# A change to a kernel

A Trainium2 kernel in raw Bass. Each change is traced through the code before it is run; then its result is given, and at the end why.

## The inputs

From the reference program:

~~~python
D_MODEL = 1024
BATCH = 1
SEQ = 256
DEPTH = 2
MLA_HEADS = 8
MLA_Q_LORA = 256
MLA_KV_LORA = 128
MLA_NOPE = 64
MLA_ROPE = 32
MLA_V = 64
MLA_WIDTH = MLA_HEADS * MLA_V
DIFF_HEADS = 4
DIFF_HEAD_DIM = 64
DIFF_WIDTH = DIFF_HEADS * 2 * DIFF_HEAD_DIM
DIFF_ROT = DIFF_HEAD_DIM // 4
ROPE_THETA = 500000.0
Q_BLOCK = 128
DEEPNORM_ALPHA = (2 * DEPTH) ** 0.25
DEEPNORM_BETA = (8 * DEPTH) ** -0.25
LN_EPS = 1e-5
RMS_EPS = 1e-6
IN_SPLITS = (MLA_Q_LORA, MLA_KV_LORA, MLA_ROPE, MLA_WIDTH,
             DIFF_WIDTH, DIFF_WIDTH, DIFF_WIDTH, DIFF_WIDTH, 2 * D_MODEL)
IN_COLS = sum(IN_SPLITS)
GRID_W = 64
CTX_LEN = 256
N_MIXERS = 2
N_HEADS = 16
N_KV_HEADS = 4
HEAD_DIM = 64
GROUP = N_HEADS // N_KV_HEADS
Q_WIDTH = N_HEADS * HEAD_DIM
KV_WIDTH = N_KV_HEADS * HEAD_DIM
WINDOW = 128
BLOCK = 128
SPAN = BLOCK + 2 * WINDOW
ROPE_BASE = 10000.0
AXIS_DIM = HEAD_DIM // 2
FOURIER_GROUPS = 4
FOURIER_GROUP_CH = D_MODEL // FOURIER_GROUPS
D_FF = 2816
N_MOD = 9
NEG_INF = -1e30
def setup_inputs(seed=0):
    out = dict(first_inputs(seed))
    for name, value in second_inputs(seed + 1).items():
        if name != "x":
            out[name + "_2"] = value
    return out
def setup_inputs(seed=0):
    import zlib
    import numpy as np
    out = dict(_drawn_inputs(seed))
    spreads = {}
    factors = {'g_q': 8.0,
     'w_q_up': 3.138,
     'g_kv': 8.0,
     'w_kv_up': 2.707,
     'diff_lambda': 3.002,
     'g_diff': 8.0,
     'w_branch_a': 2.687,
     'b_merge': 8.0,
     'mod_b_2': 4.091,
     'attn_bqkv_2': 8.0,
     'attn_sink_2': 8.0}
    for name, (base, spread) in spreads.items():
        noise = np.random.default_rng([zlib.crc32(name.encode()), seed]).standard_normal(out[name].shape)
        drawn = base * np.exp(spread * noise) if base else spread * noise
        out[name] = __import__('jax').numpy.asarray(drawn.astype(out[name].dtype))
    for name, factor in factors.items():
        out[name] = (out[name] * factor).astype(out[name].dtype)
    return out
~~~

## The kernel

This version passes the check below. Parts that the changes do not touch are left out, as marked.

~~~python
import math
from contextlib import ExitStack, contextmanager
import numpy as np
import concourse.bass as bass
from concourse import mybir
F32 = mybir.dt.float32
F32R = mybir.dt.float32r
ACT = mybir.ActivationFunctionType
ALU = mybir.AluOpType
AX = mybir.AxisListType
P = 128
TOK = 256
NT = TOK // P
D = 1024
KD = D // P
LAYERS = 2
Q_LORA, KV_LORA, ROPE = 256, 128, 32
HEADS, NOPE, DV = 8, 64, 64
QK = NOPE + ROPE
DHEADS, DD = 4, 64
DROT = DD // 4
LOW = Q_LORA + KV_LORA + ROPE
# ... lines 23 to 28 left out
LN_EPS, RMS_EPS, DIFF_EPS = 1e-5, 1e-6, 1e-5
# ... lines 30 to 34 left out
FF = 2816
FC = 256
N_FC = FF // FC
KF = FF // P
N_MOD = 9
MOD_COLS = N_MOD * KD
MOD_CHUNKS = N_MOD * D // 512
# ... lines 42 to 52 stand in the diff
N_GATES = 7
MOD_KEPT = 3 * D // 512
KEPT_EARLY = 2
ACC = ["acc0", "acc1", "acc2", "acc3"]
TURN = ["turn0", "turn1"]
SCORE = ["score0", "score1"]
# ... lines 59 to 65 left out
class Counts:
    def __init__(self):
        self.value, self.steps = {}, {}
    def next(self, name, n=1):
        self.value[name] = self.value.get(name, 0) + n
        self.steps[name] = self.steps.get(name, 0) + n
        return self.value[name]
# ... lines 73 to 75 left out
    def loop(self, eng, times, per):
        before, steps = dict(self.value), dict(self.steps)
        with eng.Fori(0, times) as turn:
            for name, n in per.items():
                self.value[name] = before.get(name, 0) + turn * n
            yield turn
            made = {k: v - steps.get(k, 0) for k, v in self.steps.items() if v != steps.get(k, 0)}
            assert made == {k: v for k, v in per.items() if v}, f"the loop's body makes {made}, not {per}"
# ... lines 84 to 92 stand in the diff
        def sb(name, shape, dt=F32):
            return scope[0].enter_context(nc.sbuf_tensor(name, shape, dt))
        def sem(name):
# ... lines 96 to 104 stand in the diff
        mod_raw = sb("mod_raw", [P, MOD_RING, 2, 512])
        mod_run = sb("mod_run", [P, 512])
# ... lines 107 to 112 left out
        mod_lat = sb("mod_lat", [P, LAYERS, MOD_COLS])
        mod_ctx = sb("mod_ctx", [P, MOD_COLS])
# ... lines 115 to 127 left out
        eps = sb("eps", [P, 1])
# ... lines 129 to 135 left out
        first = ExitStack()
        scope[0] = first
        low = sb("low", [P, NT, LOW])
# ... lines 139 to 146 left out
        low_sq = sb("low_sq", [P, 4])
# ... lines 148 to 152 left out
        diff_sq = sb("diff_sq", [P, DHEADS * NT])
# ... lines 154 to 159 left out
        probs = work[:, 0:2048].rearrange("p (s n) -> p s n", s=4)
# ... lines 161 to 165 left out
        rot = turned[:, 0:2, 0:HEADS * ROPE]
        second = ExitStack()
        scope[0] = second
# ... lines 169 to 174 left out
        scope[0] = ffn_scope
# ... lines 176 to 182 left out
        scope[0] = att_scope
# ... lines 184 to 187 left out
        scope[0] = ctx_scope
# ... lines 189 to 191 left out
        scope[0] = att_scope
# ... lines 193 to 202 left out
        scope[0] = second
# ... lines 204 to 215 left out
        moved = {b: sem(b + "_moved") for b in BANKS}
        raw_in = [sem(f"raw_in{s}") for s in range(RAW_SLOTS)]
        hi_ready = sem("hi_ready")
        lo_ready = sem("lo_ready")
        piece_done = sem("piece_done")
# ... lines 221 to 227 left out
        x_ready = sem("x_ready")
# ... lines 229 to 234 left out
        low_var = sem("low_var")
        low_std = sem("low_std")
# ... lines 237 to 244 left out
        diff_var = sem("diff_var")
        diff_std = sem("diff_std")
# ... lines 247 to 259 left out
        silu_done = sem("silu_done")
# ... lines 261 to 273 left out
        def _(sp):
            c = Counts()
            slot_at = [0]
            sp.dma_start(x[:], a["x"][0].rearrange("(t p) d -> p t d", p=P)).then_inc(x_in, 16)
            sp.dma_start(ident[:], a["ident"]).then_inc(x_in, 16)
            sp.dma_start(modb_rows, a["mod_b_2"].rearrange("l (v p) -> v l p", p=P)).then_inc(small_in, 16)
            sp.dma_start(lam_rows, a["diff_lambda"].rearrange("l a d -> (l a d)").partition_broadcast(P)).then_inc(small_in, 16)
            sp.dma_start(sink[:], a["attn_sink_2"][0].partition_broadcast(P)).then_inc(small_in, 16)
# ... lines 282 to 285 left out
                (G_KV, 2, a["g_kv"]),
                (G_DIFF, 2, a["g_diff"]),
# ... lines 288 to 296 stand in the diff
                half = dst.shape[1] // 2
                for rows in (slice(0, half), slice(half, 2 * half)):
                    sp.dma_start(dst[:, rows, :], src[:, rows, :]).then_inc(raw_in[s], 16)
            def halves(src, n=512):
# ... lines 301 to 305 left out
            w_ba = a["w_branch_a"].rearrange("l (k p) n -> l p k n", p=P)
            w_bb = a["w_branch_b"].rearrange("l (k p) n -> l p k n", p=P)
# ... lines 308 to 318 stand in the diff
                for k in range(2):
                    load(two(384), w_q[l, :, k])
                for n in range(2):
                    load(two(256), w_kv[l, :, 2 * n:2 * n + 2])
# ... lines 323 to 331 left out
            def ffn(l, j):
                def up(at):
                    for k in (0, 4):
                        s = slot()
                        dst = raw[:, s, :].rearrange("p (k h n) -> p k h n", k=4, h=2)
                        for h in range(2):
                            sp.dma_start(dst[:, :, h, :], w_up[l, j, :, k:k + 4, h, at]).then_inc(raw_in[s], 16)
# ... lines 339 to 348 stand in the diff
                    down(slice(k, k + 2))
            def square(w):
                w = w.rearrange("l (k p) n -> l p k n", p=P)
                for n in range(2):
                    halves(w[0, :, :, n * 512:n * 512 + 512])
# ... lines 354 to 362 left out
            for t in range(NT):
                sp.wait_ge(x_ready, NT * 4 * LAYERS + t + 1)
                sp.dma_start(out[0, t * P:t * P + P, :], x[:, t, :]).then_inc(out_done, 16)
            sp.wait_ge(out_done, 16 * NT)
        @block.gpsimd
        def _(pool):
# ... lines 369 to 372 left out
            def mod_load(l, at):
                for i in range(4):
                    s = i % MOD_RING
                    pool.wait_ge(mod_step, 2 * c.next("mod load"))
                    pool.dma_start(mod_raw[:, s, :, :], w_mod[l, :, 2 * i:2 * i + 2, at]).then_inc(mod_in[s], 16)
# ... lines 378 to 383 left out
            def gate_load(mod, j, stored):
# ... lines 385 to 387 left out
                pool.dma_start(gate_vectors[n].rearrange("(k p) -> p k", p=P), mod[:, v:v + KD], allow_slow_non_contiguous=True).then_inc(gate_out, 16)
# ... lines 389 to 401 left out
            pool.wait_ge(x_ready, c.next("x", 2))
# ... lines 403 to 407 left out
            pool.wait_ge(x_ready, c.next("x", 2))
# ... lines 409 to 414 left out
            for u in range(AH // 2):
# ... lines 416 to 418 left out
                nc.gpsimd.tensor_tensor(xT_lo[:, u, :], att_out[:, u % 2, :], xT_hi[:, u, :].bitcast(F32), ALU.subtract).then_inc(out_split, 1)
            pool.wait_ge(x_ready, c.next("x", 2))
# ... lines 421 to 425 left out
            pool.wait_ge(x_ready, c.next("x", 2))
# ... lines 427 to 429 left out
            pool.wait_ge(x_ready, c.next("x", 2))
            norm_rows(a["ln_g_2"][1, 1], a["ln_b_2"][1, 1])
            gate_load(mod_lat[:, 1, :], 1, LAYERS + 3)
            pool.wait_ge(x_ready, c.next("x", 2))
            norm_rows(a["ln_g_2"][1, 2], a["ln_b_2"][1, 2])
            gate_load(mod_lat[:, 1, :], 2, LAYERS + 4)
        @block.tensor
        def _(pe):
            c = Counts()
            piece_at, turn_at = [0], [0]
# ... lines 440 to 446 stand in the diff
            def landed(*names):
                for b in names:
# ... lines 449 to 475 left out
            def x_tile():
                pe.wait_ge(x_ready, c.next("x"))
            def turn_tile(t):
                x_tile()
                after = []
                for half in range(2):
                    b = turn_bank(2 * t + half)
                    dst = take(b)
                    for k in range(4):
                        m = nc.tensor.transpose(dst[:, k * P:k * P + P], x[:, t, (4 * half + k) * P:(4 * half + k + 1) * P], ident[:])
                    m.then_inc(full[b], 1)
                    after.append((b, c.now(b) + 1))
                return after
            def project_first(banks, kept):
# ... lines 490 to 492 left out
                for t in range(NT):
                    dst = take(banks[t])
                    for i in range(4):
                        if t == 0:
                            if i == 2:
                                after.append(turn_tile(1))
                            slots.append(piece())
# ... lines 500 to 502 left out
                        s = slots[i]
# ... lines 504 to 510 stand in the diff
            def project_by_tile(banks):
                dst = [take(b) for b in banks]
                slots = []
                for t in range(NT):
                    for i in range(4):
                        if t == 0:
                            slots.append(piece())
                        s = slots[i]
# ... lines 519 to 525 stand in the diff
                    if t == 0:
                        m.then_inc(first_done, 1)
            def project(banks, pieces, k0=0, n=512, after=None, xh=xT_hi, xl=xT_lo, ready=None):
                dst = [take(b) for b in banks]
                for i in range(pieces):
# ... lines 531 to 533 left out
                    if ready:
                        ready(i)
                    s = piece()
                    for t in range(NT):
# ... lines 538 to 544 stand in the diff
                pe.wait_ge(mod_step, c.next("mod", 8) + 2 * MOD_RING)
                dst = take("score1")
# ... lines 547 to 550 left out
                m.then_inc(full["score1"], 1)
            def kept_sums(first, last):
                if first == 0:
                    pe.wait_ge(mod_step, c.next("mod", 8 * MOD_KEPT) + 2 * MOD_RING)
# ... lines 555 to 557 left out
                        m = nc.tensor.matmul(bank["score1"][:, 4 * i + j:4 * i + j + 1], mod_kept[:, i, j * P:j * P + P], ones[:, 0:1],
                                             start=True, stop=True)
                if last == MOD_KEPT:
                    m.then_inc(full["score1"], 1)
# ... lines 562 to 565 left out
            for l in range(LAYERS):
                m = nc.tensor.transpose(dst[:, l * MOD_COLS:(l + 1) * MOD_COLS], modb_rows[:, l, :],
                                        ident[0:MOD_COLS, 0:MOD_COLS])
            m.then_inc(full[b], 1)
# ... lines 570 to 578 stand in the diff
                    for tiles in (range(2), range(2, 3)):
# ... lines 580 to 596 left out
                for k in range(2):
                    for half in range(2):
# ... lines 599 to 605 stand in the diff
                    if n % 2 == 0:
                        dst += [take(b) for b in ACC[n:n + 2]]
                    s = piece()
# ... lines 609 to 615 stand in the diff
                def turn_heads(src, width, n):
# ... lines 617 to 628 left out
                pe.wait_ge(diff_rotated, c.next("rot"))
# ... lines 630 to 660 left out
                def gate_pieces(n):
                    for i in range(gate_at[0], gate_at[0] + n):
# ... lines 663 to 665 left out
                        s = piece()
                        for t in range(NT):
# ... lines 668 to 674 stand in the diff
                head_values = lambda h: values(h, turned_in[h], lambda kt: v_a[:, kt, h * DV:h * DV + DV], DV)
                for h in range(HEADS):
                    ready = c.now(SCORE[h % 2]) + 1
                    if h + 1 < HEADS:
                        scores(h + 1)
                    gate_pieces(HEAD_PIECES[h])
                    pe.wait_ge(moved[SCORE[h % 2]], ready)
# ... lines 682 to 696 left out
                for h in range(DHEADS):
# ... lines 698 to 700 left out
                    pe.wait_ge(diff_probs, c.next("probs"))
# ... lines 702 to 713 left out
                def merged_half(g):
                    if g % 2 == 0:
                        pe.wait_ge(merged_ready, c.next("merged"))
# ... lines 717 to 721 left out
            def ffn(after, mods, then=None, kept=False, by_tile=True):
                def turn_hidden(half):
# ... lines 724 to 726 left out
                    for f in range(2):
                        for t in range(NT):
                            m = nc.tensor.transpose(dst[:, f * TOK + t * P:f * TOK + t * P + P],
                                                    hidden[:, half, t, f * P:f * P + P], ident[:])
                    m.then_inc(full[b], 1)
                    return b
                if after:
# ... lines 734 to 741 stand in the diff
                    turn_hidden(1)
                last = turn_hidden(0)
                last_at = c.now(last) + 1
                landed(*(b for b in TURN if b != last))
                dst = [take(b) for b in ACC]
# ... lines 747 to 753 stand in the diff
                        after = then()
                    s = piece()
                    for t in range(NT):
                        m = down(k, s, t)
                    m.then_inc(piece_done, 1)
                pe.wait_ge(moved[last], last_at)
                slots = []
                for t in range(NT):
                    for i in range(4):
# ... lines 763 to 765 left out
                        if t == NT - 1:
                            m.then_inc(piece_done, 1)
# ... lines 768 to 777 left out
            def attention(after):
                for n in range(3):
                    if n == 2:
                        ctx_turned = turn(lambda t, k: ctx_x[:, t, k * P:k * P + P], lambda: pe.wait_ge(ctx_ready, c.next("ctx")))
# ... lines 782 to 888 left out
        def _(act):
            c = Counts()
            split_at, turn_at = [0], [0]
            def split(n=1):
                for _ in range(n):
                    i = split_at[0]
                    split_at[0] += 1
                    s = i // 2 % RAW_SLOTS
# ... lines 897 to 904 stand in the diff
                return bank[b]
            def products(n):
                act.wait_ge(piece_done, c.next("piece", n) + SPLIT_SLOTS)
            def step(i):
                i.then_inc(act_step, 1)
                act.wait_ge(act_step, c.next("step"))
# ... lines 911 to 920 left out
            def turn_by_feature(g, scales, place):
                src = filled(turn_bank(g))
                for i, (scale, shift) in enumerate(scales):
                    at = slice(i * TOK, i * TOK + TOK)
# ... lines 925 to 937 left out
            def inverse_root(ready, name, value, done):
                act.wait_ge(ready, c.next(name))
# ... lines 940 to 960 stand in the diff
                    split(4)
# ... lines 962 to 970 left out
                act.wait_ge(moved["acc3"], c.next("acc3 moved") + 1)
# ... lines 972 to 986 left out
                for half in range(2):
                    for t in range(NT):
                        b = ACC[2 * half + t]
                        nc.scalar.activation(q_a[:, t, half * 384:half * 384 + 384], bank[b][:, 0:384], ACT.Copy).then_inc(moved[b], 1)
# ... lines 991 to 1010 left out
                def exps(b, p, h, m_, scale):
                    c.next(b)
                    for t in range(NT):
                        m = nc.scalar.activation(p[:, t * TOK:t * TOK + TOK], bank[b][:, t * TOK:t * TOK + TOK], ACT.Exp,
                                                 bias=neg_max[:, h, 2 * m_ + t:2 * m_ + t + 1], scale=scale,
# ... lines 1016 to 1042 left out
                for h in range(DHEADS):
# ... lines 1044 to 1049 left out
                    act.wait_ge(moved["acc3"], c.next("acc3 moved") + 1)
# ... lines 1051 to 1067 left out
            def turn_modulated(mod, j):
                act.wait_ge(moved["score1"], c.now("score1") + 1)
# ... lines 1070 to 1073 left out
            def turn_tile(mod, j, t):
                act.wait_ge(moved["score1"], c.now("score1") + 1)
                for half in range(2):
                    g = 2 * t + half
                    src, place = filled(turn_bank(g)), places[(g + 2) % 4]
                    for i in range(4):
                        at, k = slice(i * P, i * P + P), 4 * half + i
                        scale, shift = ((3 * j + i) * KD + k for i in (1, 0))
                        m = nc.scalar.activation(place[:, at], src[:, at], ACT.Identity, bias=mod[:, shift:shift + 1], scale=mod[:, scale:scale + 1])
                    m.then_inc(turn_scaled, 1)
            def ffn(src, mods, then=None, end=(LEAD, None), early=0):
                def chunk(half, n=4):
                    split(n)
                    products(4)
                    for t in range(NT):
                        nc.scalar.activation(silu_g[:, half, t, :], bank[ACC[2 * half + t]][:, FC:2 * FC], ACT.Silu).then_inc(silu_done, 1)
                def turn_hidden(k):
# ... lines 1091 to 1098 stand in the diff
                    turn_hidden(bass.ds(it * 4 + 2, 2))
                turn_hidden(slice(KF - 2, KF))
                nc.scalar.preload_act_table(ACT.Sqrt)
                split(5)
                if then:
                    turn_modulated(*then)
                split(KF - 5 - LEAD)
                c.next("piece", KF)
                norm_root(src, *end)
                if mods:
                    c.next("score1")
            def attention(end):
# ... lines 1111 to 1121 left out
                def exps(h):
# ... lines 1123 to 1126 left out
                    nc.scalar.activation(sink_exp[:, h, :], att_neg[:, h, :], ACT.Exp, bias=sink[:, h:h + 1]).then_inc(exps_ready, 1)
# ... lines 1128 to 1151 left out
            def fourier(end):
# ... lines 1153 to 1161 left out
                turn_plain(xT_hi)
                split(8 - LEAD)
# ... lines 1164 to 1173 stand in the diff
            nc.scalar.preload_act_table(ACT.Silu)
# ... lines 1175 to 1207 stand in the diff
            def filled(b):
                dve.wait_ge(full[b], c.next(b))
                return bank[b]
            def products(n):
                dve.wait_ge(piece_done, c.next("piece", n) + SPLIT_SLOTS)
# ... lines 1213 to 1220 left out
            def turn_plain(hi, lo, groups=range(4), scale=1.0, splits=False):
                for g in groups:
                    b = turn_bank(g)
                    c.next(b)
                    dve.wait_ge(turn_hi, c.next("hi"))
                    sl = lambda r: r[:, 2 * g:2 * g + 2, :].rearrange("p k n -> p (k n)")
                    nc.vector.scalar_tensor_tensor(out=sl(lo), in0=bank[b][:], scalar=scale, in1=sl(hi).bitcast(F32),
                                                   op0=ALU.mult, op1=ALU.subtract).then_inc(moved[b], 1)
                    if splits:
                        split_after(g)
            def turn_scaled_group(g, hi, lo, place):
                b = turn_bank(g)
                c.next(b)
                dve.wait_ge(turn_scaled, c.next("scaled"))
                src = place[:].rearrange("p (k n) -> p k n", n=P) if len(hi.shape) == 3 else place[:, 0:hi.shape[-1]]
                step(nc.vector.tensor_copy(hi, src))
                nc.vector.tensor_tensor(lo, src, hi.bitcast(F32), ALU.subtract).then_inc(moved[b], 1)
# ... lines 1238 to 1265 left out
            def layer_norm(update, scratch, x=x, ready=x_ready, rows=32, between=None, before_end=None, at_root=None):
                dve.wait_ge(ln_in, c.next("ln", rows))
                for t in range(NT):
# ... lines 1269 to 1278 left out
                    dve.wait_ge(std_ready, c.next("std"))
                    step(nc.vector.reciprocal(inv_std[:, t, 1:2], inv_std[:, t, 0:1]))
                    nc.vector.scalar_tensor_tensor(out=x[:, t, :], in0=scratch(t), scalar=inv_std[:, t, 1:2], in1=ln_rows[:, 1, :],
                                                   op0=ALU.mult, op1=ALU.add).then_inc(ready, 1)
# ... lines 1283 to 1301 left out
            def split_and_mod(n, features, ctx_too=False, into=mod_sum_lat[:]):
                done = 0
                for i in range(n):
                    split()
                    for k in features[done:(i + 1) * len(features) // n]:
                        mod_feature(k, ctx_too, into)
                    done = (i + 1) * len(features) // n
            def mod_store(l, at, ctx_too):
                src = filled("score1")
                if ctx_too:
                    nc.vector.tensor_tensor(mod_ctx[:, at], src[:, 4:8], modb[:, l, at], ALU.add)
                nc.vector.tensor_tensor(mod_lat[:, l, at], src[:, 0:4], modb[:, l, at], ALU.add).then_inc(moved["score1"], 1)
            def mods_stored():
                nc.vector.memset(free[:, 0:1], 0.0).then_inc(mods_ready, 1)
            def kept_store(l, j):
# ... lines 1317 to 1327 stand in the diff
                    nc.vector.tensor_copy(gains[:, i:i + 1], src)
                split_and_mod(8, range(8), True)
                dve.wait_ge(low_sq_ready, c.next("low_sq"))
                nc.vector.tensor_scalar(low_inv[:, 0:2], low_sq[:, 0:2], 1.0 / Q_LORA, RMS_EPS, ALU.mult, ALU.add)
                nc.vector.tensor_scalar(low_inv[:, 2:4], low_sq[:, 2:4], 1.0 / KV_LORA, RMS_EPS, ALU.mult, ALU.add).then_inc(low_var, 1)
# ... lines 1333 to 1335 left out
                dve.wait_ge(low_std, c.next("low_std"))
# ... lines 1337 to 1353 left out
                dve.wait_ge(moved["acc3"], c.next("acc3 moved", 2) + 1)
# ... lines 1355 to 1360 left out
                dve.wait_ge(diff_rotated, c.next("rotated"))
                split_and_mod(3, range(3), True)
                split(2)
                dve.wait_ge(moved["acc3"], c.next("acc3 moved", 2) + 1)
# ... lines 1365 to 1400 left out
                def move_gates(n):
                    gate_at[0] += n
                    at = gate_at[0] // 4 - 1
# ... lines 1404 to 1452 left out
                nc.vector.tensor_scalar(diff_inv[:], diff_sq[:], 1.0 / (2 * DD), DIFF_EPS, ALU.mult, ALU.add).then_inc(diff_var, 1)
                turn_plain(xT_hi, xT_lo, range(2))
                dve.wait_ge(diff_std, c.next("diff_std"))
# ... lines 1456 to 1467 left out
                dve.wait_ge(gates_ready, c.next("gates"))
                features = [(5,), (6,), (7,), ()]
                for branch in range(2):
                    for n in range(2):
# ... lines 1472 to 1478 left out
                        if branch:
                            dve.wait_ge(moved[b], c.next(b + " moved", 13 if n == 0 else 7) + 1)
                            for t in range(NT):
                                m = nc.vector.tensor_tensor(of(t, 0), of(t, 0), of(t, 1), ALU.add)
                            m.then_inc(merged_ready, 1)
                c.next("acc1 moved")
                turn_plain(xT_hi, xT_lo, scale=0.5)
                split_and_mod(4, range(0, 4), True)
                mod_store(*ctx_chunk(3))
                split_and_mod(1, range(4, 6), True)
                c.next("acc2 moved", 11)
                def add(t, n):
# ... lines 1491 to 1494 left out
                def update(t):
                    if t == 0:
                        dve.wait_ge(first_done, c.next("first"))
                    else:
                        products(4)
                    add(t, 1)
                    b = ACC[2 + t]
                    dve.wait_ge(moved[b], c.next(b + " moved") + 1)
# ... lines 1503 to 1508 stand in the diff
                mod_store(*ctx_chunk(4))
                mods_stored()
            def turn_modulated(splits=True, hi=xT_hi, lo=xT_lo):
                for g in range(4):
                    sl = lambda r: r[:, 2 * g:2 * g + 2, :].rearrange("p k n -> p (k n)")
# ... lines 1514 to 1525 stand in the diff
                for half in range(2):
                    b = turn_bank(2 * t + half)
                    src = filled(b)
                    for i in range(4):
                        k = 4 * half + i
# ... lines 1531 to 1541 stand in the diff
                    nc.vector.scalar_tensor_tensor(out=gated[:, t, at], in0=bank[b][:], scalar=factor, in1=gate_row[:, at],
                                                   op0=ALU.mult, op1=ALU.mult).then_inc(moved[b], 1)
                def add(t, n):
                    at, b = slice(n * 512, n * 512 + 512), ACC[2 * n + t]
                    dve.wait_ge(moved[b], c.next(b + " moved") + 1)
                    return nc.vector.scalar_tensor_tensor(out=x[:, t, at], in0=x[:, t, at], scalar=DEEPNORM, in1=gated[:, t, at],
                                                          op0=ALU.mult, op1=ALU.add, accum_out=x_sum[:, t, n:n + 1])
                if first_half:
                    first_half()
                    for do in (gate, add):
# ... lines 1552 to 1557 stand in the diff
                    else:
                        products(last_pieces)
                    for n in halves:
                        gate(t, n)
                    for n in halves:
                        m = add(t, n)
                    step(m)
                layer_norm(update, lambda t: gated[:, t, :], x, ready, rows, **splits)
# ... lines 1566 to 1568 left out
            def ffn(x, ready, mod, j, mods=None, rows=32, then=False, end={}, early=0):
                def chunk(half, features=(), n=4, into=None):
                    for i in range(n):
                        split()
                        if features:
                            mod_feature(features[i], False, into)
                    for t in range(NT):
                        b = ACC[2 * half + t]
                        dve.wait_ge(silu_done, c.next("silu_done"))
                        nc.vector.tensor_tensor(hidden[:, half, t, :], bank[b][:, 0:FC], silu_g[:, half, t, :], ALU.mult).then_inc(moved[b], 1)
                def turn_hidden(k):
                    b = next_turn()
                    c.next(b)
                    dve.wait_ge(turn_hi, c.next("hi"))
# ... lines 1583 to 1592 stand in the diff
                    chunk(0, range(4, 8) if mods else (), into=kept)
                    turn_hidden(bass.ds(it * 4 + 2, 2))
                turn_hidden(slice(KF - 2, KF))
                acc_uses(6, 5)
                split_and_mod(5, range(5) if mods else ())
                if then:
                    turn_modulated(splits=False)
                split_and_mod(3, range(5, 8) if mods else (), into=mod_kept[:, MOD_KEPT - 1, :])
                split(KF - 8 - LEAD)
                c.next("piece", 4 * N_FC)
                post_norm(x, ready, 0.5, KF, rows, **end)
                if mods:
                    kept_store(*mods)
# ... lines 1606 to 1705 left out
            def fourier():
# ... lines 1707 to 1719 left out
                split(8 - LEAD)
# ... lines 1721 to 1737 stand in the diff
    cos, sin = np.cos(angle), np.sin(angle)
    return np.concatenate([cos, cos], 1), np.concatenate([-sin, sin], 1)
def shape_constants():
    at = np.arange(TOK)
# ... lines 1742 to 1760 left out
def kernel(**inputs):
# ... lines 1762 to 1765 left out
    rows = np.arange(D).reshape(FGROUPS, 2, P)
# ... lines 1767 to 1775 left out
~~~

## The check

Each version is built for the chip and then run in the instruction-level simulator with its race detector on. The run must end, and the outputs must be finite and agree with the reference within bounds. A version can fail by a data race, a semaphore race, a deadlock, NaN or inf, wrong values, a read of memory that it has not written, or a refusal by the build. The simulator fills memory that was never written with NaN and refuses most reads of bytes that still belong to an earlier tile. The race detector takes semaphore waits and drains, with what follows from them, as order. Queue order serves between TensorE's matmuls and transposes, except in the row-tile case below; on another engine it does not order a compute instruction's write after an earlier compute instruction's read, whatever the distance. It also counts as data races, when nothing orders them, two engines on one PSUM bank and 32-partition quadrant, reads included; two matmuls from different row tiles of one tiling mode into one bank and quadrant; and two Pool instructions in which different Q7 cores both read or both write the same 16 partitions, the cores being counted from each operand's start partition. A wait on an engine's compute instruction covers its earlier compute instructions. Most reads of SBUF or PSUM bytes last written under another tensor's name are refused, padding included.

## Change 1, to the kernel above

~~~diff
--- before.py
+++ after.py
@@ -42,11 +42,12 @@
 CTX_CHUNKS = 5 * D // 512 // LAYERS
 FGROUPS, FCH = 4, 256
 FHALF = FCH // 2 + 1
-RAW_SLOTS = 4
+RAW_SLOTS = 5
 PIECE = 1024
 LOAD = 2 * PIECE
 RAW_PIECES = 2 * RAW_SLOTS
-SPLIT_SLOTS = 4
+SPLIT_SLOTS = 6
+EARLY = 2
 LEAD = SPLIT_SLOTS - 1
 LAYER_PIECES = 64
 MOD_RING = 2
@@ -84,9 +85,11 @@
         for name, n in per.items():
             self.value[name] = before.get(name, 0) + times * n
             self.steps[name] = steps.get(name, 0) + times * n
-def piece_width(i):
-    i = i % LAYER_PIECES if i < LAYER_PIECES + LEAD else 0
-    return 384 if 24 <= i < 28 else 256 if 28 <= i < 32 else PIECE
+def piece_part(r, i):
+    at = i % LAYER_PIECES if i < LAYERS * LAYER_PIECES else 4
+    if at < 4:
+        return r.rearrange("p (k n) -> p k n", k=2)[:, :, 0:LOW]
+    return r[:, 0:384 if 24 <= at < 28 else 256 if 28 <= at < 32 else PIECE]
 def program(nc, a, out):
     with ExitStack() as ctx:
         scope = [ctx]
@@ -96,9 +99,13 @@
             return ctx.enter_context(nc.semaphore(name))
         gate_vectors = nc.dram_tensor("gate_vectors", (N_GATES, D), F32).ap()
         bank = {b: ctx.enter_context(nc.psum_tensor(b, [P, 512], F32)) for b in BANKS}
+        raw_scope = ExitStack()
+        scope[0] = raw_scope
         raw = sb("raw", [P, RAW_SLOTS, LOAD])
+        raw_scope.close()
+        scope[0] = ctx
+        w_lo = sb("w_lo", [P, RAW_PIECES, PIECE], F32R)
         w_hi = sb("w_hi", [P, SPLIT_SLOTS, PIECE], F32R)
-        w_lo = sb("w_lo", [P, SPLIT_SLOTS, PIECE], F32R)
         x = sb("x", [P, NT, D])
         xT_hi = sb("xT_hi", [P, KD, TOK], F32R)
         xT_lo = sb("xT_lo", [P, KD, TOK], F32R)
@@ -288,9 +295,11 @@
             ):
                 sp.dma_start(small_rows[at:at + n, :], src).then_inc(small_in, 16)
             def slot():
+                n = slot_at[0]
                 slot_at[0] += 1
-                sp.wait_ge(lo_ready, 2 * c.next("load"))
-                return (slot_at[0] - 1) % RAW_SLOTS
+                if n >= RAW_SLOTS:
+                    sp.wait_ge(piece_done, SPLIT_SLOTS + 2 * (n - RAW_SLOTS + 1))
+                return n % RAW_SLOTS
             def load(view, src):
                 s = slot()
                 dst = view(raw[:, s, :])
@@ -308,11 +317,11 @@
             w_out = a["w_out"].rearrange("l (k p) n -> l p k n", p=P)
             two = lambda n: lambda r: r.rearrange("p (h n) -> p h n", h=2)[:, :, 0:n]
             four = lambda r: r.rearrange("p (k n) -> p k n", k=4)
-            with c.loop(sp, LAYERS, {"load": 32}) as l:
+            for l in range(LAYERS):
                 halves(w_in[l, :, :, 0:LOW], LOW)
                 halves(w_in[l, :, :, LOW:LOW + 512])
                 def wide_chunks(at):
-                    with c.loop(sp, 2, {"load": 4}) as it:
+                    for it in range(2):
                         for u in range(2):
                             halves(w_in[l, :, :, bass.ds(it * 1024 + (LOW + at + 512 * u), 512)])
                 wide_chunks(Q_D)
@@ -339,10 +348,10 @@
                 def down(at):
                     load(two(D), w_down[l, j, :, at, :])
                 up(slice(0, FC))
-                with c.loop(sp, N_FC // 2, {"load": 4}) as it:
+                for it in range(N_FC // 2):
                     for u in range(2):
                         up(bass.ds(it * (2 * FC) + FC * (u + 1), FC))
-                with c.loop(sp, 2, {"load": 4}) as it:
+                for it in range(2):
                     for u in range(4):
                         down(bass.ds(it * 8 + 2 * u, 2))
                 for k in range(16, KF, 2):
@@ -440,7 +449,7 @@
             def piece():
                 pe.wait_ge(lo_ready, c.next("piece") + RAW_PIECES)
                 piece_at[0] += 1
-                return (piece_at[0] - 1) % SPLIT_SLOTS
+                return piece_at[0] - 1
             def take(b):
                 pe.wait_ge(moved[b], c.next(b))
                 return bank[b]
@@ -504,7 +513,7 @@
                         for kk in range(2):
                             k = 2 * i + kk
                             m = product(dst[:], xT_hi[:, k, t * P:t * P + P], xT_lo[:, k, t * P:t * P + P],
-                                        w_hi[:, s, kk * 512:kk * 512 + 512], w_lo[:, s, kk * 512:kk * 512 + 512],
+                                        w_hi[:, s % SPLIT_SLOTS, kk * 512:kk * 512 + 512], w_lo[:, s % RAW_PIECES, kk * 512:kk * 512 + 512],
                                         k == 0, k == KD - 1)
                         if t == NT - 1:
                             m.then_inc(piece_done, 1)
@@ -519,7 +528,7 @@
                         for kk in range(2):
                             k = 2 * i + kk
                             m = product(dst[t][:], xT_hi[:, k, t * P:t * P + P], xT_lo[:, k, t * P:t * P + P],
-                                        w_hi[:, s, kk * 512:kk * 512 + 512], w_lo[:, s, kk * 512:kk * 512 + 512],
+                                        w_hi[:, s % SPLIT_SLOTS, kk * 512:kk * 512 + 512], w_lo[:, s % RAW_PIECES, kk * 512:kk * 512 + 512],
                                         k == 0, k == KD - 1)
                         if t == NT - 1:
                             m.then_inc(piece_done, 1)
@@ -538,7 +547,7 @@
                         for kk in range(2):
                             k = 2 * i + kk
                             m = product(dst[t][:, 0:n], xh[:, k0 + k, t * P:t * P + P], xl[:, k0 + k, t * P:t * P + P],
-                                        w_hi[:, s, kk * 512:kk * 512 + n], w_lo[:, s, kk * 512:kk * 512 + n],
+                                        w_hi[:, s % SPLIT_SLOTS, kk * 512:kk * 512 + n], w_lo[:, s % RAW_PIECES, kk * 512:kk * 512 + n],
                                         k == 0, k == 2 * pieces - 1)
                     m.then_inc(piece_done, 1)
             def mod_sum(ctx_too):
@@ -570,9 +579,7 @@
             b = next_turn()
             m = nc.tensor.transpose(take(b)[:, 0:N_SMALL], small_rows, ident[0:N_SMALL, 0:N_SMALL])
             m.then_inc(full[b], 1)
-            per = {"piece": 64, "x": 2, "turn0": 16, "turn1": 16, "acc0": 14, "acc1": 14, "acc2": 12, "acc3": 12,
-                   "score0": 11, "score1": 17, "mod": 48, "low": 1, "q": 1, "k": 1, "rot": 1, "probs": DHEADS, "y": 1, "merged": 2}
-            with c.loop(pe, LAYERS, per):
+            for l in range(LAYERS):
                 after = turn(lambda t, k: x[:, t, k * P:k * P + P], x_tile)
                 def turn_latents():
                     pe.wait_ge(low_ready, c.next("low"))
@@ -599,7 +606,7 @@
                         s = piece()
                         for t in range(NT):
                             m = product(dst[2 * half + t][:, 0:384], cT_hi[:, k, t * P:t * P + P], cT_lo[:, k, t * P:t * P + P],
-                                        w_hi[:, s, 0:384], w_lo[:, s, 0:384], k == 0, k == 1)
+                                        w_hi[:, s % SPLIT_SLOTS, 0:384], w_lo[:, s % RAW_PIECES, 0:384], k == 0, k == 1)
                         m.then_inc(piece_done, 1)
                 dst = []
                 for n in range(4):
@@ -609,7 +616,7 @@
                     for t in range(NT):
                         o = n % 2 * 256
                         m = product(dst[n // 2 * 2 + t][:, o:o + 256], cT_hi[:, 2, t * P:t * P + P], cT_lo[:, 2, t * P:t * P + P],
-                                    w_hi[:, s, 0:256], w_lo[:, s, 0:256], True, True)
+                                    w_hi[:, s % SPLIT_SLOTS, 0:256], w_lo[:, s % RAW_PIECES, 0:256], True, True)
                     m.then_inc(piece_done, 1)
                 mod_sum(False)
                 pe.wait_ge(q_ready, c.next("q"))
@@ -668,7 +675,7 @@
                             for kk in range(2):
                                 k = i % 4 * 2 + kk
                                 m = product(bank[ACC[2 + t]][:], xT_hi[:, k, t * P:t * P + P], xT_lo[:, k, t * P:t * P + P],
-                                            w_hi[:, s, kk * 512:kk * 512 + 512], w_lo[:, s, kk * 512:kk * 512 + 512],
+                                            w_hi[:, s % SPLIT_SLOTS, kk * 512:kk * 512 + 512], w_lo[:, s % RAW_PIECES, kk * 512:kk * 512 + 512],
                                             k == 0, k == KD - 1)
                         m.then_inc(piece_done, 1)
                     gate_at[0] += n
@@ -734,8 +741,7 @@
                     project(ACC[0:2], 4, after=after)
                 else:
                     project_first(ACC[0:2], kept)
-                per = {"piece": 8, "acc0": 1, "acc1": 1, "acc2": 1, "acc3": 1, "turn0": 1, "turn1": 1}
-                with c.loop(pe, N_FC // 2, per):
+                for _ in range(N_FC // 2):
                     project(ACC[2:4], 4)
                     turn_hidden(0)
                     project(ACC[0:2], 4)
@@ -747,7 +753,7 @@
                 def down(k, s, t):
                     for n in range(2):
                         m = product(dst[2 * n + t][:], hT_hi[:, k, t * P:t * P + P], hT_lo[:, k, t * P:t * P + P],
-                                    w_hi[:, s, n * 512:n * 512 + 512], w_lo[:, s, n * 512:n * 512 + 512], k == 0, k == KF - 1)
+                                    w_hi[:, s % SPLIT_SLOTS, n * 512:n * 512 + 512], w_lo[:, s % RAW_PIECES, n * 512:n * 512 + 512], k == 0, k == KF - 1)
                     return m
                 for k in range(KF - 4):
                     if k == 4 and then:
@@ -897,8 +903,7 @@
                     if i % 2 == 0:
                         act.wait_ge(raw_in[s], 32 * c.next(f"raw{s}"))
                     act.wait_ge(piece_done, c.next("split"))
-                    n = piece_width(i)
-                    nc.scalar.activation(w_hi[:, i % SPLIT_SLOTS, 0:n], raw[:, s, i % 2 * PIECE:i % 2 * PIECE + n],
+                    nc.scalar.activation(piece_part(w_hi[:, i % SPLIT_SLOTS, :], i), piece_part(raw[:, s, i % 2 * PIECE:(i % 2 + 1) * PIECE], i),
                                          ACT.Copy).then_inc(hi_ready, 1)
             def filled(b):
                 act.wait_ge(full[b], c.next(b))
@@ -940,21 +945,20 @@
                 nc.scalar.activation(value, value, ACT.Sqrt).then_inc(done, 1)
             def norm_root(x=x, ahead=LEAD, then=None):
                 if ahead:
-                    split(2)
+                    split(EARLY)
                 for t in range(NT):
                     act.wait_ge(mean_ready, c.next("mean"))
                     step(nc.scalar.activation(squares[:, t, :], x[:, t, :], ACT.Square, bias=neg_mean[:, t:t + 1],
                                               accum_out=square_sum[:, t:t + 1]))
                     nc.scalar.activation(inv_std[:, t, 0:1], square_sum[:, t:t + 1], ACT.Sqrt, bias=eps[:], scale=1.0 / D).then_inc(std_ready, 1)
                     if t == 0 and ahead:
-                        split(ahead - 2)
+                        split(2)
                     if t == 0 and then:
                         then()
+                if ahead:
+                    split(ahead - EARLY - 2)
             split(LEAD)
-            per = {"split": 64, "raw0": 8, "raw1": 8, "raw2": 8, "raw3": 8, "piece": 64, "step": NT,
-                   "turn0": 16, "turn1": 16, "score0": 11, "score1": 17, "acc0": 6, "acc1": 6, "acc3 moved": 12,
-                   "low_var": 1, "max": HEADS + DHEADS, "diff_var": 1, "mean": NT}
-            with c.loop(act, LAYERS, per):
+            for l in range(LAYERS):
                 turn_plain(xT_hi)
                 c.next("score1", 4)
                 def chunk(banks, dst, function=ACT.Copy):
@@ -1091,8 +1095,7 @@
                     src = filled(next_turn())
                     nc.scalar.activation(hT_hi[:, k, :].rearrange("p k n -> p (k n)"), src[:], ACT.Copy).then_inc(turn_hi, 1)
                 chunk(0, 4 - early)
-                per = {"split": 8, "raw0": 1, "raw1": 1, "raw2": 1, "raw3": 1, "piece": 8, "turn0": 1, "turn1": 1}
-                with c.loop(act, N_FC // 2, per) as it:
+                for it in range(N_FC // 2):
                     chunk(1)
                     turn_hidden(bass.ds(it * 4, 2))
                     chunk(0)
@@ -1164,10 +1167,10 @@
                 c.next("piece", 8)
                 norm_root(x, *end)
             def first_tile(l, j):
-                return SPLIT_SLOTS, lambda: turn_tile(mod_lat[:, l, :], j, 0)
+                return LEAD, lambda: turn_tile(mod_lat[:, l, :], j, 0)
             def second_tile(l, j):
+                turn_tile(mod_lat[:, l, :], j, 1)
                 nc.scalar.preload_act_table(ACT.Silu)
-                turn_tile(mod_lat[:, l, :], j, 1)
             nc.scalar.preload_act_table(ACT.Silu)
             turn_modulated(mod_lat[:, 0, :], 0)
             ffn(x, True, (mod_ctx, 0))
@@ -1175,33 +1178,32 @@
             ffn(ctx_x, True, (mod_lat[:, 0, :], 1))
             attention(first_tile(0, 2))
             second_tile(0, 2)
-            ffn(x, True, end=first_tile(1, 0), early=1)
+            ffn(x, True, end=first_tile(1, 0))
             second_tile(1, 0)
-            ffn(x, True, early=1)
+            ffn(x, True)
             fourier(first_tile(1, 2))
             second_tile(1, 2)
-            ffn(x, False, end=(0, None), early=1)
+            ffn(x, False, end=(0, None))
         @block.vector
         def _(dve):
             c = Counts()
             split_at, turn_at = [0], [0]
-            nc.vector.memset(raw[:, 0:2, :].rearrange("p s (k n) -> p s k n", k=4)[:, :, :, LOW:512], 0.0).then_inc(piece_done, SPLIT_SLOTS)
+            nc.vector.memset(eps[:], LN_EPS).then_inc(piece_done, SPLIT_SLOTS)
             nc.vector.memset(ones[:], 1.0).then_inc(lo_ready, RAW_PIECES)
             for i, b in enumerate(BANKS):
                 nc.vector.memset(free[:, i:i + 1], 0.0).then_inc(moved[b], 1)
             nc.vector.memset(free[:, len(BANKS):len(BANKS) + 1], 0.0).then_inc(x_ready, 2)
             nc.vector.memset(free[:, len(BANKS) + 1:len(BANKS) + 2], 0.0).then_inc(mod_step, 2 * MOD_RING)
             nc.vector.memset(free[:, len(BANKS) + 2:len(BANKS) + 3], 0.0).then_inc(ctx_step, 1)
-            nc.vector.memset(eps[:], LN_EPS)
             nc.vector.memset(mean_factor[:], -1.0 / D)
             def split(n=1):
                 for _ in range(n):
                     i = split_at[0]
                     split_at[0] += 1
                     dve.wait_ge(hi_ready, c.next("split"))
-                    n = piece_width(i)
-                    nc.vector.tensor_tensor(w_lo[:, i % SPLIT_SLOTS, 0:n], raw[:, i // 2 % RAW_SLOTS, i % 2 * PIECE:i % 2 * PIECE + n],
-                                            w_hi[:, i % SPLIT_SLOTS, 0:n].bitcast(F32), ALU.subtract).then_inc(lo_ready, 1)
+                    nc.vector.tensor_tensor(piece_part(w_lo[:, i % RAW_PIECES, :], i),
+                                            piece_part(raw[:, i // 2 % RAW_SLOTS, i % 2 * PIECE:(i % 2 + 1) * PIECE], i),
+                                            piece_part(w_hi[:, i % SPLIT_SLOTS, :], i).bitcast(F32), ALU.subtract).then_inc(lo_ready, 1)
             def step(i):
                 i.then_inc(dve_step, 1)
                 dve.wait_ge(dve_step, c.next("step"))
@@ -1317,11 +1319,8 @@
                 at = slice(3 * j * KD, 3 * j * KD + 4 * MOD_KEPT)
                 nc.vector.tensor_tensor(mod_lat[:, l, at], filled("score1")[:, 0:4 * MOD_KEPT], modb[:, l, at], ALU.add).then_inc(moved["score1"], 1)
                 mods_stored()
-            split()
-            per = {"split": 64, "piece": 64, "step": 50, "mod": 48, "mod_ctx": 40, "mod_in0": 12, "mod_in1": 12, "turn0": 16, "turn1": 16, "score0": 11, "score1": 17, "acc0": 6, "acc1": 6,
-                   "hi": 10, "low_sq": 1, "low_std": 1, "acc1 moved": 14, "acc3 moved": 12, "bias": 32, "gates": 1,
-                   "diff_sq": DHEADS, "diff_std": 1, "mean": NT, "std": NT, "scaled": 4, "acc2 moved": 12, "ln": 32, "first": 1, "rotated": 1}
-            with c.loop(dve, LAYERS, per) as l:
+            split(EARLY + 1)
+            for l in range(LAYERS):
                 turn_plain(xT_hi, xT_lo, splits=True)
                 for i, src in enumerate((cols[:, bass.ds(2 * l + G_Q, 1)], cols[:, bass.ds(2 * l + G_Q + 1, 1)],
                                          cols[:, bass.ds(l + G_KV, 1)], diff_gain[:, bass.ds(l, 1)])):
@@ -1503,6 +1502,7 @@
                 products(4)
                 for t in range(NT):
                     add(t, 0)
+                split(EARLY)
                 for k in (6, 7):
                     mod_feature(k, True)
                 layer_norm(update, lambda t: wide[:, t, 0:D], between=split)
@@ -1514,12 +1514,10 @@
                     turn_scaled_group(g, sl(hi), sl(lo), places[g])
                     if splits:
                         split_after(g)
-            def turn_tile(t):
-                for half in range(2):
+            def turn_tile(t, halves=range(2)):
+                for half in halves:
                     sl = lambda r: r[:, 4 * half:4 * half + 4, t * P:t * P + P]
                     turn_scaled_group(2 * t + half, sl(xT_hi), sl(xT_lo), places[(2 * t + half + 2) % 4])
-                    if t == 0 and half == 0:
-                        split()
             def modulate_tile(t):
                 lat = mod_lat[:, 1, :]
                 dve.wait_ge(moved["score1"], c.now("score1") + 1)
@@ -1531,11 +1529,12 @@
                         m = nc.vector.tensor_scalar(xmT[:, k, t * P:t * P + P], src[:, i * P:i * P + P], lat[:, 4 * KD + k:4 * KD + k + 1],
                                                     lat[:, 3 * KD + k:3 * KD + k + 1], ALU.mult, ALU.add)
                     m.then_inc(moved[b], 1)
-            by_tile = dict(between=split, before_end=lambda: turn_tile(0), at_root=split)
+            by_tile = dict(between=split, before_end=lambda: turn_tile(0, (0,)), at_root=lambda: turn_tile(0, (1,)))
             def second_tile():
                 split()
                 turn_tile(1)
-            def post_norm(x, ready, factor, last_pieces, rows=32, first_half=None, **splits):
+                split(LEAD - EARLY - 2)
+            def post_norm(x, ready, factor, last_pieces, rows=32, first_half=None, last=False, **splits):
                 dve.wait_ge(gate_in, 16 * c.next("gate"))
                 def gate(t, n):
                     at, b = slice(n * 512, n * 512 + 512), ACC[2 * n + t]
@@ -1552,6 +1551,8 @@
                         for t in range(NT):
                             do(t, 0)
                 halves = range(1 if first_half else 0, 2)
+                if not last:
+                    split(EARLY)
                 def update(t):
                     if t == 0:
                         dve.wait_ge(first_done, c.next("first"))
@@ -1583,10 +1584,7 @@
                     sl = lambda r: r[:, k, :].rearrange("p k n -> p (k n)")
                     nc.vector.tensor_tensor(sl(hT_lo), bank[b][:], sl(hT_hi).bitcast(F32), ALU.subtract).then_inc(moved[b], 1)
                 chunk(0, n=4 - early)
-                per = {"split": 8, "silu_done": 4, "hi": 2, "turn0": 1, "turn1": 1}
-                if mods:
-                    per.update({"mod": 8, "mod_in0": 2, "mod_in1": 2})
-                with c.loop(dve, N_FC // 2, per) as it:
+                for it in range(N_FC // 2):
                     kept = mod_kept[:].rearrange("p m n -> p (m n)")[:, bass.ds(it * 512, 512)]
                     chunk(1, range(0, 4) if mods else (), into=kept)
                     turn_hidden(bass.ds(it * 4, 2))
@@ -1721,17 +1719,17 @@
                 post_norm(x, x_ready, 1.0, 4, first_half=lambda: products(4), **by_tile)
             c.next("acc0 moved", LAYERS * 14)
             turn_modulated()
-            at_once = dict(between=split, before_end=lambda: split(LEAD - 1))
+            at_once = dict(between=split, before_end=lambda: split(LEAD - EARLY - 1))
             ffn(x, x_ready, mod_lat[:, 0, :], 0, mods=(0, 2), then=True, end=at_once)
             ffn(ctx_x, ctx_ready, mod_ctx, 0, mods=(1, 0), rows=0, then=True, end=at_once)
             attention()
             second_tile()
-            ffn(x, x_ready, mod_lat[:, 0, :], 2, mods=(1, 1), end=by_tile, early=1)
+            ffn(x, x_ready, mod_lat[:, 0, :], 2, mods=(1, 1), end=by_tile)
             second_tile()
-            ffn(x, x_ready, mod_lat[:, 1, :], 0, mods=(1, 2), end=dict(between=split, before_end=lambda: modulate_tile(0)), early=1)
+            ffn(x, x_ready, mod_lat[:, 1, :], 0, mods=(1, 2), end=dict(between=split, before_end=lambda: modulate_tile(0)))
             fourier()
             second_tile()
-            ffn(x, x_ready, mod_lat[:, 1, :], 2, early=1)
+            ffn(x, x_ready, mod_lat[:, 1, :], 2, end=dict(last=True))
 def rope(n, positions, base, dims):
     freq = (np.float32(base) ** (-np.arange(0, dims, dims // n, dtype=np.float32) / np.float32(dims))).astype(np.float32)
     angle = (positions.astype(np.float32)[:, None] * freq[None, :]).astype(np.float32)
~~~

### Trace

1. Hunks in the diff's order.
- Constants: `RAW_SLOTS` 4→5, so `RAW_PIECES` = 10. `SPLIT_SLOTS` 4→6, so `LEAD` = 5. `EARLY = 2` is new.
- `piece_part` replaces `piece_width`. It takes the two 416-wide parts for the LOW pieces.
- `raw` is allocated in a scope closed at once, then `w_lo` [P,10,1024] follows on the freed bytes. `w_hi` gets 6 slots.
- SP: `slot()` waits on `piece_done` instead of `lo_ready`, and its loops become Python loops.
- PE: `piece()` returns an unwrapped index. `w_hi` is taken mod 6 and `w_lo` mod 10. Layer and ffn loops are unrolled.
- ACT: `split` uses `piece_part`; `norm_root` issues 2, 2 and `ahead-4` pieces; `first_tile` returns `LEAD`; a table preload moves; `early=1` goes.
- DVE: the raw memset goes and `eps` carries the first `piece_done` increment. There are 3 splits before the layers, `split(EARLY)` before the norms, and halves of `turn_tile` in two hooks.

2. Space and alias. `raw` is 5·2048·4 = 40960 bytes per partition and `w_lo` is 10·1024·4 = 40960. Before, 32768+16384+16384 = 65536; now 40960+24576 = 65536. With no growth, the sum holds. Piece i sits in raw at slot `i//2 % 5`, half `i%2`, which is byte offset (i%10)·4096, the same as `w_lo[:, i % 10]`. The subtraction is therefore exactly in place, element on element. An fp32 `tensor_tensor` has no two-port mode according to the Trainium skill's VectorE page, so its halves are not streamed out of order.

3. Are names honoured? The DMA writes `raw`; ACT reads `raw`; DVE reads `raw` and writes `w_lo`; PE reads `w_lo`; the next DMA writes `raw`. Each read finds the last write under its own name, provided only loaded columns are read.

4. Padding. Layer pieces: LOW gives 0–3, the next chunk 4–7, `wide_chunks(Q_D)` 8–23, `two(384)` 24–27, `two(256)` 28–31. `piece_part` gives 2×416 for at 0–3, 384 for 24–27 and 256 for 28–31. For i = 64, at = 0; for i = 127, at = 63; for i = 128, at = 4, so full width. The removed memset of LOW:512 served ACT's and DVE's former full-width reads. PE's `project` reads `kk*512:kk*512+n`; its call for LOW is left out, so n is not shown there. The printed producer side is consistent.

5. May SP overwrite too early? Load n=5 reuses slot 0 and waits for 6+2·1 = 8: the initial 6 plus pieces 0 and 1 done. Load 6 waits for 10, so pieces 2 and 3 are done. Load 37 waits for 72, so 66 pieces are done, 64 and 65 included (load 32, the same slot). The Trainium skill's TensorE page states that matmuls complete in program order, and `m.then_inc(piece_done, 1)` sits on the last matmul of each piece. PE has waited on `lo_ready`, DVE on `hi_ready`, so ACT's and DVE's raw reads precede too. Closed by `sp.wait_ge(piece_done, SPLIT_SLOTS + 2 * (n - RAW_SLOTS + 1))`.

6. `w_hi` reuse. ACT for piece i waits on `piece_done` ≥ i+1. For i=5 the initial 6 suffices; i=6 needs 7, so piece 0 is done and 6%6 = 0. PE's done increment follows `lo_ready`, so DVE's read of that slot is over.

7. Loads and `raw_in`. Both printed paths issue two DMAs of 16, and ACT waits on `32 * c.next(f"raw{s}")`. Slot reuse waits for the earlier load's consumption, so increments of two loads cannot mix. Five slots do not divide 32 loads a layer, but indices are now Python integers in the unrolled loops, so register-loop periodicity is not needed.

8. Counter effects of unrolling. `loop` advanced each count by times·n; unrolled bodies make the same n per trip by the former assertion. Turn banks advance by an even number (16 each per layer, one each per ffn trip). `bass.ds` with integer starts gives the same slices.

9. Initial increments. `eps` brings `piece_done` to 6 and `ones` brings `lo_ready` to 10; PE adds `RAW_PIECES` to its waits, and ACT/DVE `products` add `SPLIT_SLOTS`. PE increments only after a DVE-produced `lo_ready`, so no wait is met by alternative increments. ACT's use of `eps` follows its `piece_done` wait.

10. ffn totals. ACT: 4+40+5+(22−5−5)+5 = 66 = 44+22 pieces. DVE: 4+40+5+3+(22−8−5) = 61, then 5 ahead: at_once 2+1+2; by_tile 2+1, then `second_tile` 1+1. These agree if `between` fires once, as the old at_once sum 1+2 = 3 implies. Start: DVE 3 plus two from `split_after` (its body is left out; the old 1+2 = 3 implies two) makes 5. Fourier: 3+2+3 = 8.

11. Do early splits block? The last four ffn pieces, 18–21, finish only in the t=1 pass. `split(EARLY)` makes pieces 22 and 23, needing 16 and 17, which finish individually (`range(KF - 4)`). ACT issues both before `mean_ready`, and DVE needs only these before `update(0)`. Pieces 24 and 25 need 18 and 19, done by PE's t=1 pass on banks already taken. No cycle shows.

12. Could a hook deadlock? At at_once, `before_end` makes the fifth piece, whose `hi` ACT now issues after both roots. It must stand after DVE's second `mean_ready`; likewise `between`, now the third piece, must follow the first one. These lines of `layer_norm` are left out, as is the order of `before_end` and `at_root`, which decides that group 0 precedes group 1. Only the names suggest a suitable order. This stays open.

13. Layer totals. Old DVE made 64 a layer with 1 in `between` and 2 in `turn_plain`; new code adds `EARLY`, so unseen splits must contain `LEAD` once to stay at 64. The printed 4+1 do not depend on it. The printed lines cannot settle it; elsewhere the lead is written symbolically (`split(8 - LEAD)`, `split(KF - 8 - LEAD)`).

14. `second_tile`. PE in `project_first` needs pieces 0 and 1, then the x tile, then 2 and 3. DVE has three done before x tile 1 and makes the fourth before waiting on `turn_scaled`; the fifth comes after. ACT issues its five pieces before `turn_tile(..., 1)`. No engine waits for a later one.

15. Weighing. No fault follows from the printed lines. The riskiest new access is the in-place `w_lo` over `raw`, closed by the `piece_done` wait in `slot()` together with the `hi_ready`/`lo_ready` chain. If something fails, a wait cycle in the norm hooks or an unadjusted split count is the likeliest, then an unwritten padding read. The forecast is that it passes.

Verdict before the run: it passes the check (chance of passing: 62 in 100).

### Result

The version deadlocked.

~~~text
DeadlockException: Deadlock detected!
simulate(): machine quiescent with 10 timeline(s) still parked — deadlock:
  Core 0: DVE waits for ACT, ACT waits for DVE.
  The program has branches, so an instruction said to be still to come may never run.
  Core 0: DVE is stuck at I-12800 (TensorTensor, kernel.py:1204): hi_ready (Sem121) is 66 and must be >= 67. ACT I-10270 (Activation, kernel.py:906) would add 1, but comes 3 instructions after I-10265, where ACT is stuck; 423 more instructions would add to it.
  Core 0: ACT is stuck at I-10265 (Activation, kernel.py:951): mean_ready (Sem154) is 0 and must be >= 1. DVE I-12816 (TensorScalarPtr, kernel.py:1272) would add 1, but comes 9 instructions after I-12800, where DVE is stuck; 17 more instructions would add to it.
  Core 0: PE is stuck at I-2591 (EventSemaphore, just before kernel.py:558): mod_step (Sem134) is 50 and must be >= 52. DVE I-12807 (TensorScalarPtr, kernel.py:1301) would add 1, but comes 4 instructions after I-12800, where DVE is stuck; 241 more instructions would add to it.
  Core 0: PL is stuck at I-15733 (FusedRegOps, just before kernel.py:386): x_ready (Sem131) is 2 and must be >= 4. DVE
~~~

## Trying a fix

Step 13 left this count open. PE's `mod_step` is 50, the initial 4 plus 46 of 48, so features 6 and 7 of layer 0 are missing: DVE stands in the new `split(EARLY)` before them. ACT has made 66 pieces, 64 plus `EARLY`, and waits for `mean_ready`. DVE asks for `hi_ready` 67. The old layer had 64 splits: two likely in `turn_plain`, one in `between`, 61 others. Now 3 + 2 + 61 = 66 precede `split(EARLY)`, so its first piece is likely already number 67, which ACT makes only after the first mean. Raising DVE's start from 1 to 3 and adding `split(EARLY)` while the printed tail stayed 4 + 1 set this off. The tail must be 8 - `LEAD` = 3. Cutting its first call restores 63 pieces before `mod_store(*ctx_chunk(3))` and 64 before the norm.

~~~diff
--- before.py
+++ after.py
@@ -1483,5 +1483,5 @@
                 c.next("acc1 moved")
                 turn_plain(xT_hi, xT_lo, scale=0.5)
-                split_and_mod(4, range(0, 4), True)
+                split_and_mod(7 - LEAD, range(0, 4), True)
                 mod_store(*ctx_chunk(3))
                 split_and_mod(1, range(4, 6), True)
~~~

The call now makes two splits and still all four features, so DVE reaches `split(EARLY)` with 64 pieces, takes the two that ACT has already made, and goes on to the mean. The layer again totals 64 and the next one starts three ahead. Space and semaphore totals stay as they are. The risk is the left-out order of the norm hooks, and a literal count in the left-out splits of `attention`, either of which this deadlock may have hidden. Chance of passing: 66 in 100.

The patched version passed the check.

The run confirms that two splits fewer in DVE's tail clear the deadlock, and that the left-out hook order and `attention` counts, which the forecast feared, do not fail in the simulator; the patched version was not run on a chip. It cures the fault and gives up no part of the change. "The tail must be" is too strong: dropping the layer's printed `split(2)` would lower the total equally, untested. The split of the 64 rests on left-out lines.

## Why change 1 failed

The deciding rule is that DVE may need no piece before its mean that ACT makes only after waiting for that mean. It comes from the code's own semaphore waits, confirmed by the message.

Before the change DVE reached the norm with 1 + 63 = 64 pieces and took the next one in `between=split`, while ACT had already made two beyond 64. The deeper start and the added `split(EARLY)` used up that margin, because no other count in DVE's layer shrank.

A chip would hang too (not run): the Trainium skill's hang-debugging page names unsatisfiable semaphore waits as a cause.

The trace in hindsight. Step 13 stopped short. It had the deciding sum, "Old DVE made 64 a layer" and "new code adds `EARLY`", and said what the unseen splits would have to contain for the total to stay at 64, but it left the running totals before the mean uncompared. No printed line of that layer supported that compensation; the symbolic leads it quotes stand in other blocks. The fixed `split_and_mod(4, range(0, 4), True)` stands shortly before the norm, and no printed hunk lowers a count in that layer.

Taking the old total as the working number gives 3 + 63 + 2 = 68 pieces that DVE asks for before its mean. ACT's count depends on unseen splits: 59 + 5 + 2 = 66 if they shrink with `LEAD`, 68 if they do not. The printed lines could therefore raise the doubt about a gap of two, and the message settled it.

Step 11 applied the right test, pieces needed before the mean, only to the ffn, whose counts do balance. Step 8 used the old loop assertion to carry counters over, yet the assertion had gone and DVE's body now made two more splits, so "the same n per trip" did not hold for DVE. That sentence of step 8 is false, and so is the forecast of step 15 that the version passes. The possible cycle in step 12 concerned the order of the hooks, and the patched version passed with that order as it was.

To carry over. When a change deepens a split-ahead pipeline or moves its splits, recount each engine's pieces, against a loop's declared per-trip count where there was one, and compare the running totals at each wait between the two engines, not only at the end of the layer.
